# A change to a kernel

A Trainium2 kernel in Tile. Each change is traced through the code before it is run; then its result is given, and at the end why.

## The inputs

From the reference program:

~~~python
D_MODEL = 1024
BATCH = 1
SEQ = 256
DEPTH = 1
D_MIX = D_MODEL
MLSTM_HEADS = 4
MLSTM_DQK = D_MODEL // 16
MLSTM_DV = D_MODEL // 8
GDN_HEADS = 4
GDN_DK = D_MODEL // 8
GDN_DV = D_MODEL // 8
CONV_K = 4
CHUNK = 64
GATE_SOFTCAP = 15.0
ML_QK = MLSTM_HEADS * MLSTM_DQK
ML_V = MLSTM_HEADS * MLSTM_DV
GD_QK = GDN_HEADS * GDN_DK
GD_V = GDN_HEADS * GDN_DV
SPLIT_SIZES = (ML_QK, ML_QK, ML_V, ML_V, MLSTM_HEADS, MLSTM_HEADS,
               GD_QK, GD_QK, GD_V, GD_V, GDN_HEADS, GDN_HEADS)
SPLIT_OFFSETS = tuple(int(o) for o in np.cumsum(SPLIT_SIZES)[:-1])
D_IN_PROJ = int(sum(SPLIT_SIZES))
N_MEM = 256
XA_HEADS = 4
XA_DH = D_MODEL // XA_HEADS
N_EXPERTS = 32
TOP_K = 4
D_EXPERT = D_MODEL
SWIGLU_LIMIT = 7.0
SWIGLU_ALPHA = 1.702
MOE_BLOCK = 256
DEEPNORM_ALPHA = (2.0 * DEPTH) ** 0.25
DEEPNORM_BETA = (8.0 * DEPTH) ** -0.25
LN_EPS = 1e-5
NORM_EPS = 1e-6
kernel_name = 'hybrid_mlstm_gdn_memxattn_moe_deepnorm'
~~~

The reference program's inputs, by name, type and shape:

~~~text
x: float32 [1, 256, 1024]
mem: float32 [1, 256, 1024]
w_in: float32 [1, 1024, 3600]
mlstm_b_i: float32 [1, 4]
mlstm_b_f: float32 [1, 4]
mlstm_norm_w: float32 [1, 512]
gdn_conv_w: float32 [1, 4, 1536]
gdn_a_log: float32 [1, 4]
gdn_dt_bias: float32 [1, 4]
gdn_norm_w: float32 [1, 128]
w_out: float32 [1, 1024, 1024]
ln1_g: float32 [1, 1024]
ln1_b: float32 [1, 1024]
xa_wq: float32 [1, 1024, 1024]
xa_wk: float32 [1, 1024, 1024]
xa_wv: float32 [1, 1024, 1024]
xa_wo: float32 [1, 1024, 1024]
ln2_g: float32 [1, 1024]
ln2_b: float32 [1, 1024]
router_w: float32 [1, 1024, 32]
router_b: float32 [1, 32]
exp_w_gu: float32 [1, 32, 1024, 2048]
exp_b_gu: float32 [1, 32, 2048]
exp_w_down: float32 [1, 32, 1024, 1024]
exp_b_down: float32 [1, 32, 1024]
ln3_g: float32 [1, 1024]
ln3_b: float32 [1, 1024]
~~~

## The kernel

This version passes the check below. Parts that the changes do not touch are left out, as marked.

~~~python
import math
from contextlib import ExitStack
import concourse.bass as bass
import concourse.tile as tile
from concourse import mybir
from concourse.masks import make_identity
from concourse._compat import with_exitstack
F32 = mybir.dt.float32
F32R = mybir.dt.float32r
BF16 = mybir.dt.bfloat16
I32 = mybir.dt.int32
U32 = mybir.dt.uint32
# ... lines 13 to 15 left out
P = 128
D = 1024
KT = 8
T = 256
NH = 4
NE = 32
SLOTS = 64
ALPHA = 2.0 ** 0.25
LN_EPS = 1e-5
NORM_EPS = 1e-6
BIG = 1.0e30
OFF = 10000.0
# ... lines 28 to 34 stand in the diff
OVERFLOW_AT = 11
SLOTS2 = ("mth", "mtl", "kTh", "kTl", "vmh", "vml")
class Lanes:
    def __init__(self):
        self.now, self.lanes = 0.0, []
    def add(self, gen, delay=0.0):
        self.lanes.append([self.now + delay, gen])
    def run(self, main):
        blocked = None
        while True:
            lane = next((l for l in self.lanes if l[0] <= self.now), None)
            if lane is not None:
                self.step(lane)
            elif blocked is None or blocked():
# ... lines 49 to 66 left out
    def drain(self):
        while self.lanes:
            lane = min(self.lanes, key=lambda l: l[0])
# ... lines 70 to 84 left out
def kernel_body(
    ctx: ExitStack,
    tc: tile.TileContext,
    x, x_t, mem_t, w_in, small, mlstm_norm_w, gdn_norm_w, w_out, ln1_g, ln1_b, xa_wq, xa_wk, xa_wv, xa_wo, ln2_g, ln2_b, ln2_c,
# ... lines 89 to 92 left out
    slots=SLOTS,
):
# ... lines 95 to 97 left out
    cst = ctx.enter_context(tc.tile_pool(name="cst", bufs=1, side="left"))
    psp = ctx.enter_context(tc.tile_pool(name="psp", bufs=1, space=bass.MemoryType.PSUM))
    def psum(name):
        return psp.tile([P, 512], F32, tag="tr", name=name, bufs=2)
# ... lines 102 to 104 left out
    ident = cst.tile([P, P], F32, tag="ident", name="ident")
    make_identity(nc, ident)
    rings = [ctx.enter_context(tc.tile_pool(name="ring0", bufs=RINGS[0], side="left"))]
    taken2 = []
    def chunk(name, r=0):
        if r == 2:
            taken2.append(name)
            return at([P, 2048], SLOTS2[(len(taken2) - 1) % 6], name=name)
        return rings[r].tile([P, 2048], F32, tag=f"w{r}", name=name)
    com = ctx.enter_context(tc.tile_pool(name="com", bufs=1, side="left"))
# ... lines 115 to 118 left out
    def ct(shape, tag, dtype=F32, name=None, bufs=None):
        return com.tile(shape, dtype, tag=tag, name=name or tag, bufs=bufs)
    def wt(shape, tag, dtype=F32, name=None, bufs=None):
        return cw.tile(shape, dtype, tag=tag, name=name or tag, bufs=bufs)
    def ft(shape, tag, dtype=F32, name=None, bufs=None):
        return mix.tile(shape, dtype, tag=tag, name=name or tag, bufs=bufs)
    pin = tc.keep_in_program_order
    lanes = Lanes()
    x2d = ct([P, 2, D], "x")
# ... lines 128 to 138 stand in the diff
    nc.scalar.activation(junk0, junk0, AF.Tanh)
    pin(nc.scalar.dma_start(sml, small))
    gst = sml[:, 0:128].rearrange("p (k g c) -> p k g c", k=KT, g=4)
    convw = sml[:, 128:176].rearrange("p (j b) -> p j b", j=4)
    bcol = sml[:, 176:177]
    acol = sml[:, 177:178]
    mixed2 = wt([P, 2, D], "mixed")
# ... lines 146 to 165 stand in the diff
            if self.then is not None:
                self.then()
        def split(self, i):
            if self.parts[i] is not None:
                return
            n, w = (4, 256) if self.rows is None else (2, 512)
            both = wt([P, 2, n, w], "whl", F32R, bufs=3)
            hi, lo = both[:, 0], both[:, 1]
            src = self.tv[:, i * n:i * n + n]
            nc.scalar.activation(hi, src, AF.Copy)
            (nc.gpsimd if self.name in pool_split and i == 1 else nc.vector).tensor_sub(lo, src, hi)
            self.parts[i] = (hi, lo)
            done.add((self.name, i))
    pool_split = ("gk1", "mk0", "mq0", "gq0", "wk0", "wk1")
    def products(pieces):
        blocks, cuts = [], []
        for p in pieces:
            if p["blk"] not in blocks:
                blocks.append(p["blk"])
            if (p["blk"], p["part"]) not in cuts:
                cuts.append((p["blk"], p["part"]))
        loaded, cut, banks = [0], [0], {}
        def ahead(i):
# ... lines 189 to 192 left out
            while cut[0] < len(cuts) and cut[0] <= i + (2 if i else 1):
                blk, part = cuts[cut[0]]
                blk.split(part)
                cut[0] += 1
        for p in pieces:
            blk, i, fresh = p["blk"], cuts.index((p["blk"], p["part"])), False
            if p["ready"] is not None and not p["ready"]():
                ahead(i - 1)
                yield p["ready"]
            ahead(i)
            if p["key"] not in banks:
                banks[p["key"]], fresh = p["bank"]("pp_" + blk.name), True
            ps = banks[p["key"]]
            xh, xl = p["xs"]()
# ... lines 207 to 214 stand in the diff
                kx = k - p["kx"]
                if c is None:
                    o = ps[:, j * T:j * T + T]
                    a = (wh[:, k_, js], wl[:, k_, js], xh[:, kx, :], xl[:, kx, :])
                else:
                    o = ps
                    a = (xh[:, kx, js], xl[:, kx, js], wh[:, k_, :], wl[:, k_, :])
                nc.tensor.matmul(o, a[0], a[2], start=fresh, stop=False, skip_group_check=True)
                fresh = False
                nc.tensor.matmul(o, a[0], a[3], start=False, stop=False, skip_group_check=True)
# ... lines 225 to 234 stand in the diff
        return psp.tile([P, 512], F32, tag="pp", name=name, bufs=2)
    def sv(name):
        return psp.tile([P, 512], F32, tag="sv", name=name, bufs=4)
    def transpose_split(src, c, xs, bank=psum, qs=(0, 1), later=0.0):
        for q in qs:
            ps = bank("ps_tr")
            pv = ps.rearrange("p (k t) -> p k t", k=4)
            for i in range(4):
                k = q * 4 + i
                nc.tensor.transpose(pv[:, i, :], src[:, k * P:k * P + P], ident)
            nc.scalar.activation(xs[0][:, q * 4:q * 4 + 4, c * P:c * P + P], pv, AF.Copy)
# ... lines 246 to 248 left out
    def xs_pair(tag="xt"):
        return (ct([P, KT, T], tag + "h", F32R), ct([P, KT, T], tag + "l", F32R))
    def rsqrt(o, a, t):
        nc.vector.tensor_scalar(t.bitcast(I32), a.bitcast(I32), 1, None, ALU.logical_shift_right)
        nc.vector.tensor_scalar(o.bitcast(I32), t.bitcast(I32), -1.0, RSQRT_MAGIC, ALU.mult, ALU.add)
        for _ in range(3):
# ... lines 255 to 264 left out
    def bc2(m):
        return m.unsqueeze(1).to_broadcast([P, 2, P])
    def bc4(m):
        return m.unsqueeze(1).to_broadcast([P, NH, P])
    done = set()
    def wait(*flags):
        while not all(f in done for f in flags):
            yield 0.0, 0.4
    ti = ft([P, P], "r_f", I32, "ti")
# ... lines 274 to 312 left out
    nc.gpsimd.tensor_scalar(convw, convw, 0.5, None, ALU.mult)
    warm = sv("ps_warm")
    for _ in range(WARM):
        nc.tensor.matmul(warm[:, 0:P], ident, ident, start=True, stop=True)
    for q in range(4):
        qs = slice(2 * q, 2 * q + 2)
        pin(nc.scalar.activation(xs[0][:, qs, :], xt_in[:, qs, :], AF.Copy))
        pin(nc.vector.tensor_sub(xs[1][:, qs, :], xt_in[:, qs, :], xs[0][:, qs, :]))
# ... lines 321 to 329 stand in the diff
        pin(nc.scalar.activation(sgn[32:64], acol[32:64], AF.Exp))
        nc.vector.tensor_scalar(sgn[32:64], sgn[32:64], -1.0, None, ALU.mult)
        ps_g = psum("ps_g")
        for k in range(KT):
            for i, (a, b) in enumerate(((gph, xs[0]), (gph, xs[1]), (gpl, xs[0]))):
                nc.tensor.matmul(ps_g[:, 0:T], a[:, k].rearrange("p g c -> p (g c)"), b[:, k, :], start=(k == 0 and i == 0),
# ... lines 336 to 341 stand in the diff
        r_w = ft([64, T], "r_w")
        r_i = ft([32, T], "r_i")
        cum = ft([64, T], "cum")
# ... lines 345 to 351 stand in the diff
        yield 0.0, 1.5
        nc.scalar.activation(r_e, r_t, AF.Exp)
        nc.vector.tensor_scalar(r_w, r_e, 1.0, None, ALU.add)
        nc.scalar.activation(r_t, r_w, AF.Ln)
        nc.vector.scalar_tensor_tensor(r_e, r_w, -1.0, r_e, ALU.add, ALU.subtract)
        yield 0.0, 2.0
        nc.vector.tensor_tensor(r_t, r_t, r_e, ALU.subtract)
        nc.vector.scalar_tensor_tensor(r_t, r_f, 0.0, r_t, ALU.max, ALU.add)
        nc.vector.tensor_scalar(r_t, r_t, sgn, None, ALU.mult)
        for c in range(2):
            cs = slice(c * P, c * P + P)
            nc.vector.tensor_tensor_scan(cum[:, cs], ones_r, r_t[:, cs], 0.0, ALU.mult, ALU.add)
        nc.vector.tensor_copy(RD[32:64], cum[32:64])
        nc.vector.tensor_scalar(RC[32:64], cum[32:64, 0:P], cum[32:64, P - 1:P], -1.0, ALU.subtract, ALU.mult)
        nc.vector.scalar_tensor_tensor(RA[0:32], r_i, 15.0, cum[0:32], ALU.mult, ALU.subtract)
        nc.vector.tensor_tensor_scan(RD[0:32, 0:P], ones_r[0:32], RA[0:32, 0:P], 0.0, ALU.mult, ALU.max)
        cmi = ft([32, 1], "cmi")
        nc.vector.tensor_tensor(cmi, RD[0:32, P - 1:P], cum[0:32, P - 1:P], ALU.add)
# ... lines 370 to 376 stand in the diff
            nc.tensor.transpose(ps_c[:, c * 160:c * 160 + 64], RA[:, cs], ident[0:64, 0:64])
            nc.tensor.transpose(ps_c[:, c * 160 + 64:c * 160 + 128], RD[:, cs], ident[0:64, 0:64])
            nc.tensor.transpose(ps_c[:, c * 160 + 128:c * 160 + 160], RB[:, cs], ident[0:32, 0:32])
        nc.tensor.transpose(ps_c[:, 320:384], RC, ident[0:64, 0:64])
        nc.vector.tensor_copy(gc, ps_c[:, 0:384])
        nc.scalar.activation(kend, gc[:, 352:356], AF.Exp)
        for c in range(2):
            nc.scalar.activation(em[c], m_c[c], AF.Exp, scale=-1.0)
        nc.scalar.activation(eg1, gcum_c[1], AF.Exp)
        yield 0.7, 1.2
        done.add("gates")
# ... lines 388 to 402 left out
    def conv_silu(ps, blk, o):
        y = ft([P, T], "cv_y", bufs=2)
        s = ft([P, T], "cv_s", bufs=2)
        nc.scalar.activation(y, ps, AF.Copy, scale=convw[:, 3, blk:blk + 1])
        for sh in range(1, 4):
            nc.vector.scalar_tensor_tensor(y[:, sh:T], ps[:, 0:T - sh], convw[:, 3 - sh, blk:blk + 1], y[:, sh:T],
# ... lines 409 to 411 left out
    def post_k(hp):
        def lane(ps):
# ... lines 414 to 417 left out
            done.add(f"k{hp}")
            yield from wait("rk")
            pt = psum("ps_t")
            for j in range(2):
                nc.tensor.transpose(pt[:, j * P:j * P + P], kT[hp * 2 + j][:, 0:P], ident)
            yield 0.43, 0.2
            for j in range(2):
                h = hp * 2 + j
                nc.scalar.activation(k0[:, h, :], pt[:, j * P:j * P + P], AF.Copy, scale=kend[:, h:h + 1])
            done.add(f"kt{hp}")
        return lane
    def post_v(hp):
        def lane(ps):
# ... lines 431 to 437 left out
            yield from wait("rk")
            pt = psum("ps_t")
            ptv = pt.rearrange("p (j c f) -> p j c f", j=2, c=2)
            for j in range(2):
                for c in range(2):
                    nc.tensor.transpose(ptv[:, j, c, :], ys[j][:, c * P:c * P + P], ident)
            yield 0.86, 0.2
            for j in range(2):
                h = hp * 2 + j
                for c in range(2):
                    nc.scalar.activation(bv[c][:, h, :], ptv[:, j, c, :], AF.Copy, scale=rk[:, c, h:h + 1])
            yield 0.0, 0.8
            done.add(f"v{hp}")
        return lane
    def post_q(hp):
        def lane(ps):
            if not ps_q2:
                ps_q2.append(psum("ps_q2"))
            for j in range(2):
                h = hp * 2 + j
                conv_silu(ps[:, j * T:j * T + T], h, qT[h])
                sq = ft([P, T], "r_f", name="sq")
# ... lines 460 to 463 left out
            done.add(f"q{hp}")
            if hp == 1:
                q2 = ft([P, T], "r_f", name="q2")
                nc.vector.tensor_copy(q2, ps_q2[0][:, 0:T])
                yield 0.0, 0.6
                pt = psum("ps_t")
                for c in range(2):
                    nc.tensor.transpose(pt[:, c * P:c * P + P], q2[:, c * P:c * P + P], ident)
# ... lines 472 to 477 left out
    def gdn_prepare():
        yield from wait("gates")
        du_l, dl_l, pk_l = [], [], []
        for c in range(2):
            cs = slice(c * P, c * P + P)
            pg = sv("ps_gb")
            for h in range(NH):
                nc.tensor.matmul(pg[:, h * P:h * P + P], ident[0:64, 32 + h:33 + h].to_broadcast([64, P]), RD[:, cs],
# ... lines 486 to 489 left out
            for h in range(NH):
                gh = gcum_c[c][:, h:h + 1]
                nc.vector.scalar_tensor_tensor(dl[:, h, :], pg[:, h * P:h * P + P], gh, low_neg, ALU.subtract, ALU.subtract)
            nc.scalar.activation(dl, dl, AF.Exp, scale=-1.0)
            yield 0.0, 0.8
            for h in range(NH):
                gh = gcum_c[c][:, h:h + 1]
                nc.vector.scalar_tensor_tensor(du[:, h, :], pg[:, h * P:h * P + P], gh, up_neg, ALU.subtract, ALU.add)
# ... lines 498 to 503 left out
        yield from wait("k0", "k1")
        for c in range(2):
            cs = slice(c * P, c * P + P)
# ... lines 507 to 512 left out
            for h in range(NH):
                nc.vector.scalar_tensor_tensor(jk, pk[:, h * P:h * P + P], 1.0, ident, ALU.mult, ALU.mult,
# ... lines 515 to 525 left out
        for c in range(2):
            n4 = dl_l[c].rearrange("p (r a) s -> p r a s", a=2)
            pt = psum("ps_nt")
            for pr in range(2):
                nc.tensor.transpose(pt[:, pr * P:pr * P + P], n4[:, pr, 1, :], ident)
# ... lines 531 to 540 left out
        done.add("rk")
        yield from wait("q0", "q1")
        for h in range(NH):
            nc.gpsimd.tensor_tensor(qe[:, h, :], qe[:, h, :], qT[h][:, P:T], ALU.mult)
        for c in range(2):
            cs = slice(c * P, c * P + P)
# ... lines 547 to 552 left out
        done.add("qd")
    XY = [(ft([P, 2, 2, P], f"X{c}"), ft([P, 2, 2, P], f"Y{c}")) for c in range(2)]
    def solve_start():
        for c in range(2):
            for t in XY[c]:
                yield 0.0, 2.4
                nc.gpsimd.tensor_copy(t.rearrange("p a r s -> p (a r) s"), bc4(ident))
    def solve(c):
        nn = Nm[c]
        X, Y = XY[c]
        def diag(t, lv, pr=None):
            b = 2 ** lv
            n = P // (2 * b)
            v = t[:, 0, 0, :] if pr is None else t[:, 0, pr, :]
            part = list(v.ap[0])
            return bass.AP(tensor=v.tensor, offset=v.offset,
                           ap=[part, [2 * b, n if pr is not None else 2 * n], [2 * P + b, 2], [1, b]])
# ... lines 570 to 583 left out
        for lv in range(1, 7):
# ... lines 585 to 597 left out
            js = slice(64, P) if lv == 6 else slice(0, P)
# ... lines 599 to 604 left out
            for i, t in enumerate((X, Y)):
                if lv < 6:
                    nc.vector.tensor_tensor(diag(t, lv), diag(t, lv), packed(pu[:, i * T:i * T + T], lv), ALU.subtract)
                else:
                    nc.vector.tensor_tensor(t[:, 1, :, js], t[:, 1, :, js], pv[:, i, :, js], ALU.subtract)
            yield 0.86 if lv < 6 else 0.43, 0.2
        yield 0.0, 0.5
        done.add(f"um{c}")
# ... lines 613 to 618 left out
    def head_out(c, po_h, dn, gate, col0, hs, flags):
        k = len(hs)
# ... lines 621 to 624 left out
        for i in range(k):
            nc.scalar.activation(jk, po_h(i), AF.Square, scale=dn[:, i:i + 1], accum_out=ss[:, i:i + 1])
# ... lines 627 to 631 left out
        yield from wait(*flags)
        for i, h in enumerate(hs):
# ... lines 634 to 636 left out
    def gdn_states():
        yield from wait("um0", "v0", "v1", "kt0", "kt1")
# ... lines 639 to 645 left out
        nc.scalar.activation(vn0, v4(pv), AF.Copy)
# ... lines 647 to 650 left out
        nc.scalar.activation(s1, v4(pss), AF.Copy)
        yield 0.86, 0.6
        pp = sv("ps_p1")
        for h in range(NH):
            nc.tensor.matmul(pp[:, h * P:h * P + P], kT[h][:, P:T], s1[:, h, :], start=True, stop=True)
        yield 0.86, 0.1
        yield from wait("um1", "qd")
        for h in range(NH):
            nc.vector.scalar_tensor_tensor(rr[:, h, :], pp[:, h * P:h * P + P], nbeg[:, h:h + 1], bv[1][:, h, :],
# ... lines 660 to 667 left out
        nc.scalar.activation(vn1, v4(pv1), AF.Copy)
# ... lines 669 to 673 left out
        done.add("gdn_banks")
        yield 1.7, 0.1
        for c, po in enumerate((po0, po1)):
            yield from head_out(c, lambda i: po[:, i * P:i * P + P], rq[:, c, :], zg[c], 512, range(NH), (f"z{c}",))
            done.add(("gdn", c))
    def post_z(c):
        def lane(ps):
# ... lines 681 to 683 left out
            for h in range(2):
                hs = slice(h * 256, h * 256 + 256)
                t = ft([P, T], "cv_s", name="zt", bufs=2)
                nc.scalar.activation(t, ps[:, hs], AF.Tanh, scale=0.5)
                nc.vector.scalar_tensor_tensor(zg[c][:, hs], t, 1.0, zg[c][:, hs], ALU.add, ALU.mult)
            yield 0.0, 1.0
            done.add(f"z{c}")
# ... lines 691 to 693 left out
    mv = [ft([P, NH, P + 1], f"mv{c}") for c in range(2)]
    og = [ft([P, 512], f"og{c}") for c in range(2)]
    for c in range(2):
        nc.gpsimd.memset(mv[c][:, :, P:P + 1], 1.0)
    def post_mt(dst, sc, flag):
        def lane(ps):
            nc.scalar.activation(dst.rearrange("p j t -> p (j t)"), ps, AF.Copy, scale=sc)
            yield 0.0, 0.6
            done.add(flag)
        return lane
    def post_mv(c):
        def lane(ps):
            nc.scalar.activation(mv[c][:, :, 0:P], v4(ps), AF.Copy)
            yield 0.0, 0.6
            done.add(f"mv{c}")
        return lane
    def post_mo(c):
        def lane(ps):
            if c == 0:
                nc.gpsimd.tensor_scalar(mnw, mnw, 0.5, None, ALU.mult)
            nc.scalar.activation(og[c], ps, AF.Tanh, scale=0.5)
            nc.vector.scalar_tensor_tensor(og[c], og[c], 1.0, mnw, ALU.add, ALU.mult)
            yield 0.0, 1.0
            done.add(f"mo{c}")
        return lane
    def mlstm_pair(hp):
        yield from wait("gates", "mq", "mk", "mv0", "mv1", *((("ml0", 0), ("ml0", 1)) if hp else ()))
        sds = []
        pcm = sv("ps_cm")
        for j in range(2):
            h = hp * 2 + j
            nc.tensor.matmul(pcm[:, j * T:j * T + T], ident[0:64, h:h + 1].to_broadcast([64, P]), RD, start=True, stop=True)
# ... lines 726 to 728 left out
            nc.vector.scalar_tensor_tensor(sd[:, 0, :], cm[:, 0:P], u_c[0][:, h:h + 1], up_neg, ALU.subtract, ALU.subtract)
            nc.vector.tensor_scalar(sd[:, 1, :], cm[:, P:T], uB0_c[:, h:h + 1], None, ALU.subtract)
            nc.vector.scalar_tensor_tensor(sd[:, 2, :], cm[:, P:T], u_c[1][:, h:h + 1], up_neg, ALU.subtract, ALU.subtract)
            nc.scalar.activation(sd, sd, AF.Exp, scale=-1.0)
            sds.append(sd)
        psts = [sv("ps_st"), sv("ps_st")]
        for s0 in range(2):
            for j, pst in enumerate(psts):
                rows = slice(j * 64, j * 64 + 64)
                nc.tensor.matmul(pst[:, s0 * T:s0 * P + T], mkT[rows, hp, s0 * P:s0 * P + P], mqT[rows, hp, s0 * P:T],
# ... lines 739 to 745 left out
        for j in range(2):
            h = hp * 2 + j
            nc.tensor.matmul(pov[0][:, j, :], sds[j][:, 0, :], mv[0][:, h, :], start=True, stop=True)
            nc.tensor.matmul(pov[1][:, j, :], sds[j][:, 1, :], mv[0][:, h, :], start=True, stop=False)
            nc.tensor.matmul(pov[1][:, j, :], sds[j][:, 2, :], mv[1][:, h, :], start=False, stop=True)
        yield 1.3, 0.2
        for c in range(2):
# ... lines 753 to 759 left out
            yield from head_out(c, lambda i: pov[c][:, i, 0:P], dn, og[c], 0, (hp * 2, hp * 2 + 1), (f"mo{c}",))
            done.add((f"ml{hp}", c))
    ms = []
    def mixed_transposed(q, flags):
        for c in range(2):
            yield from wait(*[(f, c) for f in flags])
            if not ms:
                ms.append(rings[0].tile([P, KT, T], F32R, tag="w0", name="msh"))
                ms.append(msl)
            yield from transpose_split(mixed[c], c, ms, qs=(q,))
        yield 0.0, 0.6
        done.add(("mixed", q))
# ... lines 772 to 780 left out
    def piece(blk, part, key, k0, xs_, c=None, kx=0, after=None, ready=None, bank=pp, fine=False):
        jobs.append(dict(blk=blk, part=part, key=key, k0=k0, xs=xs_, c=c, kx=kx, after=after, ready=ready, bank=bank, fine=fine))
    def job(src, c0, name, xs_, post, ready=None, then=None, bank=pp):
        blk = Block(src, c0, name, then)
        for i in range(2):
            piece(blk, i, blk, 4 * i, xs_, after=post if i else None, ready=None if i else ready, bank=bank)
    def wide(blk, xs_, c, part, after=None, **kw):
        last = blk.rows == 1 and part == 1
        piece(blk, part, (id(blk.src), blk.c0, c), blk.rows * 4 + part * 2, xs_, c, after=after if last else None, **kw)
    def wide_job(src, c0, name, xs_, post, then=None, bank=pp):
# ... lines 791 to 797 stand in the diff
        nc.sync.dma_start(mnw, mlstm_norm_w.to_broadcast([P, 512]))
        nc.sync.dma_start(gnw, gdn_norm_w.to_broadcast([P, P]))
        nc.sync.dma_start(x2d, x[0].rearrange("(c p) f -> p c f", p=P))
        for src, tag in ((ln1_g, "lng"), (ln1_b, "lnb")):
            norm_1.append(ct([P, D], tag))
            nc.sync.dma_start(norm_1[-1], src.to_broadcast([P, D]))
    of_x = {}
    for j in range(2):
        of_x[f"gk{j}"] = C_GK + j * 256, post_k(j)
        of_x[f"gv{j}"] = C_GV + j * 256, post_v(j)
        of_x[f"gq{j}"] = C_GQ + j * 256, post_q(j)
    of_x["gz"] = C_GZ, post_z
    of_x["mv"] = C_MLV, post_mv
    of_x["mo"] = C_MLO, post_mo
    of_x["mk0"] = C_MLK, post_mt(mkT, 1.0, "mk")
    of_x["mq0"] = C_MLQ, post_mt(mqT, 0.125, "mq")
    for i, n in enumerate(ORDER.split()):
        c0, post = of_x[n]
        (job if len(n) == 3 else wide_job)(
            w_in, c0, n, lambda: xs, post,
            then=loads_between if n == "gq0" else None)
    def post_res(jp, st, c):
        def lane(ps):
            for j in (2 * jp, 2 * jp + 1):
                js = slice(j * 256, j * 256 + 256)
# ... lines 823 to 825 left out
                done.add(("res", id(st), j, c))
            yield 0.0, 1.4
        return lane
    def layer_norm(c, st, gb, flag):
        yield from wait(*[("res", id(st), j, c) for j in range(4)])
        mv_ = ct([P, 2], "ln_mv", bufs=2)
        va = ct([P, 1], "ln_va", bufs=2)
        rs = ct([P, 1], "ln_rs", bufs=2)
        rt = ct([P, 1], "ln_rt", bufs=2)
        nc.vector.bn_aggr(mv_, st[:, c].rearrange("p a b -> p (a b)"))
        nc.vector.tensor_scalar(va, mv_[:, 1:2], LN_EPS, None, ALU.add)
# ... lines 837 to 840 left out
        for q in range(2):
            qs = slice(q * 512, q * 512 + 512)
            nc.vector.scalar_tensor_tensor(o[:, qs], o[:, qs], mv_[:, 0:1], g[:, qs], ALU.subtract, ALU.mult)
            nc.vector.scalar_tensor_tensor(o[:, qs], o[:, qs], rs, b[:, qs], ALU.mult, ALU.add)
            yield 0.0, (3.0, 6.0)[q]
        done.add((flag, c))
    st1 = ct([P, 2, 4, 6], "ln_st")
    wouts = [[Block(w_out, jp * 512, f"wout{hf}{jp}", rows=hf) for jp in range(2)] for hf in range(2)]
    for hf in range(2):
        for jp in range(2):
            flag = ("mixed", 1) if hf else "gdn_banks" if jp else ("mixed", 0)
            for part in range(2):
                for c in range(2):
                    wide(wouts[hf][jp], lambda: ms, c, part, post_res(jp, st1, c), ready=(lambda f: lambda: f in done)(flag),
                         bank=sv if jp else pp)
# ... lines 856 to 859 left out
    rings.append(ctx.enter_context(tc.tile_pool(name="ring1", bufs=RINGS[1], side="right", reuse_waits="tile")))
    rings.append(None)
    att = ctx.enter_context(tc.tile_pool(name="att", bufs=1, side="right", reuse_waits="tile"))
    def at(shape, tag, dtype=F32, name=None, bufs=None):
        return att.tile(shape, dtype, tag=tag, name=name or tag, bufs=bufs)
    loads = [("gu", 0, k) for k in range(KT - 2)]
    for e in range(1, n_experts):
        loads += [("gu", e, k) for k in range(KT)]
# ... lines 868 to 874 left out
    def prefetch(n):
        while n_loaded[0] < min(n, len(loads)):
            kind, e, i = loads[n_loaded[0]]
            t = chunk(f"{kind}{e}_{i}", slot_of[n_loaded[0] % len(slot_of)])
# ... lines 879 to 882 left out
            elif e < n_experts - 1:
                nc.sync.dma_start(t.rearrange("p (k f) -> p k f", k=2),
                                  exp_w_down[0, e, i * 256:i * 256 + 256, :].rearrange("(k p) f -> p k f", p=P))
            else:
                tv = t.rearrange("p (k f) -> p k f", k=KT)
                src = exp_w_down[0, e].rearrange("(k p) f -> p k f", p=P)[:, :, i * 256:i * 256 + 256]
                for ks in (slice(0, 4), slice(4, 8)) if i == 3 else (slice(0, KT),):
                    nc.sync.dma_start(tv[:, ks], src[:, ks])
    jobs = []
    kTm = [at([P, KT, T], t, F32R) for t in ("kTh", "kTl")]
    mem_sb = chunk("mem").rearrange("p (k t) -> p k t", k=KT)
    nc.sync.dma_start(mem_sb, mem_t.rearrange("(k p) t -> p k t", p=P))
    mts = (at([P, KT, T], "mth", F32R), at([P, KT, T], "mtl", F32R))
    vm = [at([P, 2, D], t, F32R) for t in ("vmh", "vml")]
# ... lines 897 to 899 left out
    for q in range(2):
        qs = slice(q * 4, q * 4 + 4)
        nc.scalar.activation(mts[0][:, qs, :], mem_sb[:, qs, :], AF.Copy)
        nc.vector.tensor_sub(mts[1][:, qs, :], mem_sb[:, qs, :], mts[0][:, qs, :])
    def x1_transposed():
        for c in range(2):
            yield from wait(("x1", c))
            tap("x1", x_sb[c], slice(c * P, c * P + P))
            if c == 0:
                xs1.extend(xs_pair())
            yield from transpose_split(x_sb[c], c, xs1, later=0.8)
        yield 0.0, 0.6
        done.add("x1t")
    def in_parts(parts, ps):
        nc.scalar.activation(parts[0], ps, AF.Copy)
        nc.vector.tensor_sub(parts[1], ps, parts[0])
# ... lines 916 to 918 left out
    def post_km(j):
        def lane(ps):
            in_parts([a[:, 2 * j:2 * j + 2, :].rearrange("p j t -> p (j t)") for a in kTm], ps)
            yield 0.0, 0.6
            done.add(f"km{j}")
        return lane
    def post_vm(jp):
        def post(c):
            def lane(ps):
                in_parts([a[:, c, jp * 512:jp * 512 + 512] for a in vm], ps)
                yield 0.0, 0.6
                done.update((f"vm{2 * jp}{c}", f"vm{2 * jp + 1}{c}"))
            return lane
        return post
    def post_qm(h):
        def lane(ps):
            done.add(f"q{h}")
# ... lines 936 to 943 left out
            done.add(f"s{h}")
# ... lines 945 to 950 left out
            for c in range(2):
                nc.scalar.activation(pr[:, c, :], ps_s[:, c * T:c * T + T], AF.Exp, bias=mx[:, c:c + 1], scale=1.0 / 16.0,
# ... lines 953 to 958 left out
            pt = psum("ps_t")
            ptv = pt.rearrange("p (m t) -> p m t", m=2)
            for c in range(2):
                for m in range(2):
                    nc.tensor.transpose(ptv[:, m, c * P:c * P + P], pr[:, c, m * P:m * P + P], ident)
            yield 0.86, 0.2
            pT = [at([P, 2, T], "pT", F32R, bufs=2) for _ in range(2)]
            in_parts(pT, ptv)
            yield 0.0, 1.4
            yield from wait(f"vm{h}0", f"vm{h}1")
# ... lines 969 to 975 left out
            if not oth:
                for t in ("mixed", "otl"):
                    both = wt([P, 2, 4, T], t, F32R, "oth")
                    oth.append((both[:, 0], both[:, 1]))
            hi, lo = (a[:, h % 2 * 2:h % 2 * 2 + 2, :] for a in oth[h // 2])
            nc.scalar.activation(hi, pov, AF.Copy)
            nc.vector.tensor_sub(lo, pov, hi)
            yield 0.0, 1.2
            done.add(f"o{h}")
        return lane
    for j in range(4):
        job(xa_wk, j * 256, f"wk{j}", lambda: mts, post_km(j), bank=sv)
    for jp in range(2):
        wide_job(xa_wv, jp * 512, f"wv{jp}", lambda: mts, post_vm(jp), bank=sv)
# ... lines 990 to 998 left out
        for part in range(2):
# ... lines 1000 to 1004 left out
        for jp, part in ((0, 1), (1, 0), (1, 1)):
            piece_xo(1, jp, c, part)
    def slots_free():
        yield from wait("x1t", *[f"vm{h}{c}" for h in range(NH) for c in range(2)])
        prefetch(RINGS[1] + EARLY + 2)
        yield from wait("q3")
# ... lines 1011 to 1013 left out
        yield from wait("s0", "s1", "s2", "s3")
        prefetch(RINGS[1] + EARLY + 4)
        for n, flags in ((5, (("wxo01", 0), ("wxo01", 1))), (7, ("o0", "o1", "o2", "o3")),
                         (8, (("wxo10", 0), ("wxo10", 1))), (9, (("wxo11", 0), ("wxo11", 1)))):
            yield from wait(*flags)
# ... lines 1019 to 1033 left out
    before = at([P, P], "before")
    ones1 = at([P, 1], "ones1")
    nc.gpsimd.memset(before, 1.0)
    nc.gpsimd.memset(ones1, 1.0)
    nc.gpsimd.affine_select(before, before, pattern=[[1, P]], compare_op=ALU.is_gt, fill=0.0, base=0, channel_multiplier=-1)
# ... lines 1039 to 1046 left out
    eps = at([P, 1], "eps")
    pl, px0, n_l = [], [], [0, 0]
    def router_start():
        nc.gpsimd.memset(eps, LN_EPS)
        gb = at([P, 2, T], "pr", name="gb", bufs=2)
        part = at([P, 2, NE], "lgs", name="part")
# ... lines 1053 to 1062 left out
    def logits(c, j):
        yield from wait(("res", id(st2), j, c))
# ... lines 1065 to 1078 left out
    def norm2(c):
        o, hs = x_sb[c], [slice(h * 512, h * 512 + 512) for h in range(2)]
        yield from wait(("res", id(st2), 3, c))
# ... lines 1082 to 1105 left out
        if c == 0:
            yield from wait("norm2")
# ... lines 1108 to 1114 left out
        if c == 1:
            yield from wait(("rank", 0))
# ... lines 1117 to 1154 left out
    rings.append(ctx.enter_context(tc.tile_pool(name="ring3", bufs=RINGS[3], side="left", reuse_waits="tile")))
# ... lines 1156 to 1216 left out
    acc = []
    def gates_transposed():
        pgt = psum("ps_gt")
        for c in range(2):
            nc.tensor.transpose(pgt[0:64, c * P:c * P + P], G[:, c].rearrange("p a e -> p (a e)"), ident)
# ... lines 1222 to 1224 left out
    def acc_start():
        acc.extend([sv(f"acc{c}{h}") for h in range(2)] for c in range(2))
        for c in range(2):
            for h in range(2):
                pin(nc.tensor.matmul(acc[c][h], GT[h * 32:h * 32 + 32, c * P:c * P + P], bdn[h * 32:h * 32 + 32, :],
                                     start=True, stop=False, skip_group_check=True))
    def acc_residual():
        for c in range(2):
            for h in range(2):
                nc.tensor.matmul(acc[c][h], idal, x_sb[c][:, h * 512:h * 512 + 512], start=False, stop=False,
                                 skip_group_check=True)
    def gather(p):
# ... lines 1237 to 1240 left out
        banks = [psum("ps_x0"), psum("ps_x1")]
# ... lines 1242 to 1245 left out
    def scatter_weights(rk, gh, gp):
# ... lines 1247 to 1250 left out
        ps = psum("ps_gp")
        for c in range(2):
            nc.tensor.transpose(ps[:, c * P:c * P + P], og_[:, c].rearrange("p a s -> p (a s)"), ident)
# ... lines 1254 to 1257 left out
    def gate_up(sel, xe, w, fills={}, in_order=False):
        pgu = [psp.tile([P, 512], F32, tag="pp", name=n, bufs=2) for n in ("ps_glu", "ps_lin")]
        bs = at([P, 2, T], "pT", F32R, "bs", bufs=2)[:, 0]
        nc.scalar.activation(bs.rearrange("p (q s) -> p q s", q=4), sel.unsqueeze(2).to_broadcast([P, 4, 64]), AF.Copy)
        for k in range(KT):
            wk = w(k)
            for i in range(2):
                for h in range(2):
                    c0 = i * 1024 + h * 512
                    first = nc.tensor.matmul(pgu[i][h * 64:h * 64 + 64, :], xe[:, k, :], wk[:, c0:c0 + 512],
                                             start=(k == 0), stop=False, skip_group_check=True)
                    if in_order and k == 0:
                        pin(first)
            if k in fills:
                fills[k]()
        for i in range(2):
            for n, bias in enumerate((bgh, bgl)):
                nc.tensor.matmul(pgu[i], bs[:, i * P:i * P + P], bias, start=False, stop=(n == 1), skip_group_check=True)
        if not act:
            ay = ct([P, 2, D], "xtl", name="ay")
            act.extend((ct([P, 4, 512], "xth", name="glu"), ay[:, 0].rearrange("p (j c s) -> p j c s", j=2, c=4),
# ... lines 1279 to 1281 left out
        nc.scalar.activation(th, gl, AF.Tanh, scale=0.851)
# ... lines 1283 to 1285 left out
    def act_transposed(b):
        ps = psum("ps_at")
        pv = ps.rearrange("p (c s) -> p c s", c=4)
        for c in range(4):
            nc.tensor.transpose(pv[:, c, :], act[0][:, 2, c * P:c * P + P], ident)
        nc.scalar.activation(act[1][:, b], pv, AF.Copy)
    def scatter_pair(gps):
        for c in range(2):
            for h in range(2):
                nc.tensor.matmul(acc[c][h], gps[h][:, c * P:c * P + P], act[2][:, h, :], start=False, stop=False,
                                 skip_group_check=True)
    def rows_of(b, h):
        return slice((h ^ b) * 64, (h ^ b) * 64 + 64)
    def down_rows(b, w, y=None, final=False):
        py = psum("ps_y")
        for kt in range(KT):
            f, c = kt // 4, kt % 4
            wk = w(kt // 2) if kt % 2 == 0 else wk
            for h in range(2):
# ... lines 1305 to 1307 left out
                nc.tensor.matmul(o.rearrange("p (i c) -> p i c", i=4) if final else o, act[1][:, b, c, f * 64:f * 64 + 64], wh,
                                 start=(kt == 0), stop=(kt == KT - 1), skip_group_check=True)
        if y is None:
            nc.vector.tensor_copy(act[2][rows_of(b, 0), 0, :], py[rows_of(b, 0), :])
            nc.scalar.activation(act[2][rows_of(b, 1), 1, :], py[rows_of(b, 1), :], AF.Copy)
# ... lines 1313 to 1316 left out
    def gate_up_of(e, **kw):
        gate_up(ident[:, 4 * e:4 * e + 4], xe_t[e // 2 % 2][:, :, e % 2 * 64:e % 2 * 64 + 64], w_of("gu", e), **kw)
    def norm_row(i, h):
        ps = psum("ps_gb")
        nc.tensor.matmul(ps, ident[0:8, 2 * i + h:2 * i + h + 1].to_broadcast([8, P]), act[0][0:8, 3], start=True, stop=True)
        return ps
    def rows_of_norm3(i):
        for h in range(2):
            nc.scalar.activation(gb3[:, i, h * 512:h * 512 + 512], norm_row(i, h), AF.Copy)
# ... lines 1326 to 1333 left out
    def overflow(p):
        spare = [chunk(f"ov_w{i}", slot_of[(n_loaded[0] + i) % len(slot_of)]) for i in range(2)]
        for t in spare:
            nc.sync.dma_start(t[0:1, :], gu_src(0, 0)[0:1, :])
        def w_chunk(src, i):
            t = spare[i % 2]
            nc.gpsimd.dma_start(t if len(src.shape) == 2 else t.rearrange("p (k f) -> p k f", k=2), src)
            return t
        cnt_v = nc.values_load(cnt_i, min_val=0, max_val=T)
        with tc.If(cnt_v > SLOTS):
            with tc.For_i(0, n_experts) as e:
# ... lines 1345 to 1350 left out
                nc.vector.tensor_copy(bs0, ident[:, bass.ds(e * 4, 4)])
                for rnd in range(1, T // SLOTS):
# ... lines 1353 to 1355 left out
                    ps = psum("ps_x")
                    for c in range(2):
                        nc.vector.tensor_scalar(ohr[:, c], iom, rk_[:, c:c + 1], None, ALU.is_equal)
                        gather_tile(ps, c, ohr, 0, KT)
                    xe2 = xe_t[p % 2][:, :, 0:64]
                    nc.scalar.activation(xe2, ps.rearrange("p (k s) -> p k s", k=KT), AF.Copy)
# ... lines 1362 to 1370 left out
                    for c in range(2):
                        for h in range(2):
                            nc.tensor.matmul(acc[c][h], gp2[h * 64:h * 64 + 64, c * P:c * P + P], y2[h * 64:h * 64 + 64, :],
# ... lines 1374 to 1381 left out
    for p in range(n_pairs):
# ... lines 1383 to 1388 left out
        if p == 0:
            for i, src in enumerate((ln3_g, ln3_b, ln2_g, ln2_b)):
                nc.sync.dma_start(act[0][2 * i:2 * i + 2, 3, :], src[0].rearrange("(h f) -> h f", h=2))
# ... lines 1392 to 1400 left out
        if not final:
            if p == 1:
                norm2_end(0)
                gate_up_of(b, fills={1: lambda: norm2_end(1), 6: acc_residual})
            elif p:
                gate_up_of(b)
            gather(p + 1)
            weights_half(p, 0)
            down_rows(0, w_of("dn", a))
            weights_half(p, 1)
            act_transposed(1)
# ... lines 1412 to 1418 stand in the diff
                fills[4 + i] = lambda i=i: rows_of_norm3(i)
            gate_up_of(b, fills=fills)
    def down_columns(i):
        cs = slice(i * P, i * P + P)
        w = weights["dn", last, i].rearrange("p (k h f) -> p k h f", k=KT, h=2)
        rows = [rows_of(1, h) for h in range(2)]
        py = [psum("ps_y"), pp("ps_y")]
        for kt in range(KT):
            f, c = kt // 4, kt % 4
            for h in range(2):
                nc.tensor.matmul(py[h][rows[h], 0:P], act[1][:, 1, c, f * 64:f * 64 + 64], w[:, kt, h, :],
                                 start=(kt == 0), stop=(kt == KT - 1), skip_group_check=True)
        nc.vector.tensor_copy(act[2][rows[0], 0, cs], py[0][rows[0], 0:P])
        nc.scalar.activation(act[2][rows[1], 1, cs], py[1][rows[1], 0:P], AF.Copy)
    def scatter_columns(i):
        for h in range(2):
            c0 = i % 2 * 256 + h * P
            for c in range(2):
                nc.tensor.matmul(acc[c][i // 2][:, c0:c0 + P], gps[h][:, c * P:c * P + P], act[2][:, h, i * P:i * P + P],
                                 start=False, stop=(i % 2 == 1 and h == 1), skip_group_check=True)
    def stats_columns(i):
        for c in range(2):
            nc.vector.bn_stats(st3[:, c, i, :], acc[c][i // 2][:, i % 2 * 256:i % 2 * 256 + 256])
    down_rows(0, w_of("dn", last - 1), final=True)
    act_transposed(1)
    st3 = act[0][:, 0, 0:48].rearrange("p (c n s) -> p c n s", c=2, n=4)
    mv3 = mt([P, 2, 2], "mv3")
# ... lines 1446 to 1483 stand in the diff
_OUTS = [((1, 256, 1024), 'float32')]
def _layouts(inputs):
    import numpy as _np
    a = {n: _np.asarray(v) for n, v in inputs.items()}
    w = a["w_in"][0]
    a["x_t"] = a["x"][0].T
    a["mem_t"] = a["mem"][0].T
    gates = [w[:, c:c + NH] for c in (C_IF + NH, C_BA + NH, C_IF, C_BA)]
    g = _np.stack(gates, axis=1).reshape(KT, P, NH * NH).transpose(1, 0, 2).reshape(P, -1)
# ... lines 1493 to 1496 left out
    a["ln2_c"] = _np.stack([a["ln2_g"][0], a["ln2_b"][0]]).reshape(2, KT, P).transpose(2, 0, 1)
    a["small"] = _np.concatenate([g, conv, cols], axis=1)
    return {n: _np.ascontiguousarray(a[n]) for n in _INS}
def kernel(**inputs):
# ... lines 1501 to 1503 left out
    from concourse import mybir as _mybir
    from concourse.bass_utils import run_bass_kernel_spmd as _run
    nc = _bacc.Bacc("TRN2", target_bir_lowering=False, num_devices=1)
    arrays, args = {}, []
    for name, a in _layouts(inputs).items():
        arrays[f"in_{name}_dram"] = a
        args.append(nc.dram_tensor(f"in_{name}_dram", a.shape, _mybir.dt.from_np(a.dtype), kind="ExternalInput").ap())
    for i, (shape, dtype) in enumerate(_OUTS):
        dt = _mybir.dt.from_np(_np.dtype(dtype))
        args.append(nc.dram_tensor(f"out_{i}_dram", shape, dt, kind="ExternalOutput").ap())
# ... lines 1514 to 1518 left out
~~~

## The check

Each version is built for the chip and then run in the instruction-level simulator with its race detector on. The run must end, and the outputs must be finite and agree with the reference within bounds. A version can fail by a data race, a semaphore race, a deadlock, NaN or inf, wrong values, a read of memory that it has not written, or a refusal by the build. The simulator fills memory that was never written with NaN and refuses most reads of bytes that still belong to an earlier tile. Tile gives a tile its slot at its first write; tiles of one tag take their slots in the order in which the code first writes them, while other ready work may be reordered; a deadlock over slots is found when the kernel is built. The race detector takes semaphore waits and drains, with what follows from them, as order. Queue order serves between TensorE's matmuls and transposes, except in the row-tile case below; on another engine it does not order a compute instruction's write after an earlier compute instruction's read, whatever the distance. It also counts as data races, when nothing orders them, two engines on one PSUM bank and 32-partition quadrant, reads included; two matmuls from different row tiles of one tiling mode into one bank and quadrant; and two Pool instructions in which different Q7 cores both read or both write the same 16 partitions, the cores being counted from each operand's start partition. A wait on an engine's compute instruction covers its earlier compute instructions. Most reads of SBUF or PSUM bytes last written under another tensor's name are refused, padding included.

## Change 1, to the kernel above

~~~diff
--- before.py
+++ after.py
@@ -28,7 +28,7 @@
 RSQRT_MAGIC = 1597463007.0
 C_MLQ, C_MLK, C_MLV, C_MLO = 0, 256, 512, 1024
 C_IF, C_GQ, C_GK, C_GV, C_GZ, C_BA = 1536, 1544, 2056, 2568, 3080, 3592
-ORDER = "gk0 mv gk1 mk0 mq0 gq0 gv0 mo gv1 gq1 gz"
+ORDER = "mv gk0 gk1 mk0 mq0 gq0 gv0 mo gv1 gq1 gz"
 RINGS = (6, 3, 6, 5)
 WARM = 10
 EARLY = 3
@@ -128,11 +128,12 @@
     x_sb = [x2d[:, c, :] for c in range(2)]
     xs = (ct([P, KT, T], "xth", F32R), ct([P, KT, T], "xtl", F32R))
     xt_in = chunk("xt_in").rearrange("p (k t) -> p k t", k=KT)
-    gk0_in = chunk("gk0_in").rearrange("p (k c) -> p k c", k=KT)
+    mv0_in = chunk("mv0_in").rearrange("p (k c) -> p k c", k=4)
     for q in range(4):
         qs, rows = slice(2 * q, 2 * q + 2), slice(q * 256, q * 256 + 256)
         nc.sync.dma_start(xt_in[:, qs, :], x_t[rows, :].rearrange("(k p) t -> p k t", p=P))
-        nc.sync.dma_start(gk0_in[:, qs, :], w_in[0, rows, C_GK:C_GK + 256].rearrange("(k p) c -> p k c", p=P))
+        if q < 2:
+            nc.sync.dma_start(mv0_in[:, qs, :], w_in[0, rows, C_MLV:C_MLV + 512].rearrange("(k p) c -> p k c", p=P))
     sml = ft([P, 178], "sml")
     junk0 = ft([P, 1], "junk0")
     nc.vector.memset(junk0, 0.0)
@@ -146,20 +147,22 @@
     msl = wt([P, KT, T], "otl", F32R, "msl")
     gphl = wt([P, 2, KT, 4, 32], "whl", F32R, "gphl", bufs=3)
     gph, gpl = gphl[:, 0], gphl[:, 1]
-    gk0_parts = [wt([P, 2, 4, 256], "whl", F32R, "gk0hl", bufs=3) for _ in range(2)]
+    mv0_parts = [wt([P, 2, 2, 512], "whl", F32R, "mv0hl", bufs=3) for _ in range(2)]
     nc.gpsimd.memset(gph.bitcast(F32), 0.0)
     nc.gpsimd.memset(gpl.bitcast(F32), 0.0)
     class Block:
         def __init__(self, src, c0, name, then=None, rows=None):
             self.src, self.c0, self.name, self.then, self.rows = src, c0, name, then, rows
-            self.parts = [(t[:, 0], t[:, 1]) for t in gk0_parts] if name == "gk0" else [None, None]
+            self.parts = [(t[:, 0], t[:, 1]) for t in mv0_parts] if name == "mv0" else [None, None]
         def load(self):
-            if self.name == "gk0":
+            if self.name == "mv0":
                 return
             if self.rows is not None:
                 self.tv = chunk(self.name).rearrange("p (k c) -> p k c", k=4)
-                nc.sync.dma_start(self.tv, self.src[0, self.rows * 512:self.rows * 512 + 512, self.c0:self.c0 + 512]
-                                  .rearrange("(k p) c -> p k c", p=P))
+                for ks in (slice(0, 2), slice(2, 4)) if self.name == "mv1" else (slice(0, 4),):
+                    r0 = self.rows * 512
+                    nc.sync.dma_start(self.tv[:, ks], self.src[0, r0 + ks.start * P:r0 + ks.stop * P, self.c0:self.c0 + 512]
+                                      .rearrange("(k p) c -> p k c", p=P))
             else:
                 self.tv = chunk(self.name).rearrange("p (k c) -> p k c", k=KT)
                 nc.sync.dma_start(self.tv, self.src[0, :, self.c0:self.c0 + 256].rearrange("(k p) c -> p k c", p=P))
@@ -207,8 +210,6 @@
             wh, wl = blk.parts[p["part"]]
             c = p["c"]
             steps = [(j, k_) for j in ((0, 1) if c is None else (c,)) for k_ in range(4 if c is None else 2)]
-            if blk.name == "gk0":
-                steps.sort(key=lambda v: v[1])
             for n, (j, k_) in enumerate(steps):
                 js = slice(j * P, j * P + P)
                 k = p["k0"] + k_
@@ -225,10 +226,11 @@
                 nc.tensor.matmul(o, a[1], a[2], start=False, stop=(k == KT - 1), skip_group_check=True)
                 if p["fine"]:
                     yield 0.65
-                elif blk.name == "gk0":
-                    yield 0.35
+                elif blk.name == "mv0":
+                    yield 0.65
                 elif n == 3 or len(steps) == n + 1:
                     yield 1.28
+            done.add(("product", blk.name, p["part"]))
             if p["after"] is not None:
                 lanes.add(p["after"](ps), 0.3)
     def pp(name):
@@ -321,9 +323,10 @@
         if q == 0:
             pin(nc.scalar.activation(gph[:, :, :, 0:4], gst, AF.Copy))
             pin(nc.vector.tensor_sub(gpl[:, :, :, 0:4], gst, gph[:, :, :, 0:4]))
-        hi, lo = (gk0_parts[q // 2][:, i, q % 2 * 2:q % 2 * 2 + 2] for i in range(2))
-        pin(nc.scalar.activation(hi, gk0_in[:, qs, :], AF.Copy))
-        pin(nc.vector.tensor_sub(lo, gk0_in[:, qs, :], hi))
+        if q < 2:
+            hi, lo = (mv0_parts[q][:, i] for i in range(2))
+            pin(nc.scalar.activation(hi, mv0_in[:, qs, :], AF.Copy))
+            pin(nc.vector.tensor_sub(lo, mv0_in[:, qs, :], hi))
     def gates():
         pin(nc.vector.tensor_scalar(b15, bcol, 1.0 / 15.0, None, ALU.mult))
         nc.vector.memset(sgn[0:32], -1.0)
@@ -336,6 +339,7 @@
                                  stop=(k == KT - 1 and i == 2))
             if k % 2:
                 yield 0.7, (1.4 if k < KT - 1 else 0.3)
+        yield from wait(("mv1", 1))
         r_f = ft([64, T], "r_f")
         r_t = ft([64, T], "r_t")
         r_e = ft([64, T], "r_e")
@@ -345,7 +349,7 @@
         nc.scalar.activation(r_f[0:32], ps_g[0:32, 0:T], AF.Tanh, bias=b15[0:32], scale=1.0 / 15.0)
         nc.scalar.activation(r_i, ps_g[64:96, 0:T], AF.Tanh, bias=b15[64:96], scale=1.0 / 15.0)
         nc.scalar.activation(RA[32:64], ps_g[96:128, 0:T], AF.Tanh, scale=0.5)
-        nc.vector.tensor_scalar(r_f[32:64], ps_g[32:64, 0:T], bcol[32:64], None, ALU.add)
+        pin(nc.vector.tensor_scalar(r_f[32:64], ps_g[32:64, 0:T], bcol[32:64], None, ALU.add))
         nc.vector.tensor_scalar(r_f[0:32], r_f[0:32], -15.0, None, ALU.mult)
         nc.vector.tensor_scalar(RA[32:64], RA[32:64], 0.5, 0.5, ALU.mult, ALU.add)
         nc.vector.scalar_tensor_tensor(r_t, r_f, -1.0, r_f, ALU.mult, ALU.min)
@@ -370,7 +374,7 @@
         nc.vector.tensor_tensor_scan(RD[0:32, P:T], ones_r[0:32], RA[0:32, P:T], cmi, ALU.mult, ALU.max)
         nc.vector.tensor_tensor(RB, RD[0:32], cum[0:32], ALU.add)
         nc.vector.tensor_scalar(RC[0:32], RA[0:32, 0:P], cum[0:32, P - 1:P], None, ALU.add)
-        yield 0.0, 4.5
+        yield from wait(("product", "gk1", 0))
         ps_c = psum("ps_c")
         for c in range(2):
             cs = slice(c * P, c * P + P)
@@ -791,7 +795,7 @@
         for r in range(2):
             blk = Block(src, c0, f"{name}{r}", then if r else None, rows=r)
             order = [(c, i) for c in range(2) for i in range(2)]
-            for c, part in order if bank is pp and r == 0 else [(c, i) for i, c in order]:
+            for c, part in order if bank is pp and r == 0 and name != "mv" else [(c, i) for i, c in order]:
                 wide(blk, xs_, c, part, post(c), bank=bank)
     norm_1 = []
     def loads_between():
@@ -1412,7 +1416,7 @@
             if p == OVERFLOW_AT:
                 overflow(p)
         else:
-            gb3 = rings[0].tile([P, 2, D], F32, tag="w0", name="gb3")
+            gb3, o3 = (rings[0].tile([P, 2, D], F32, tag="w0", name=n) for n in ("gb3", "o3"))
             fills = {}
             for i in range(2):
                 fills[2 + i] = lambda i=i: weights_half(p, i)
@@ -1446,38 +1450,47 @@
     va3, rs3, rt3, nm3, nr3, sd3 = (mt([P, 2, 1], n) for n in ("va3", "rs3", "rt3", "nm3", "nr3", "sd3"))
     nc.ordered = {"gpsimd", "tensor", "vector", "scalar"}
     nc.scalar.activation(junk, eps, AF.Sqrt)
+    hs = [slice(h * 512, h * 512 + 512) for h in range(2)]
+    def scaled(c):
+        nc.vector.tensor_tensor(o3[:, c, hs[0]], acc[c][0], gb3[:, 0, hs[0]], ALU.mult)
     down_columns(0)
     for i in range(1, 4):
         down_columns(i)
         scatter_columns(i - 1)
         stats_columns(i - 1)
+        if i > 1:
+            scaled(i - 2)
     scatter_columns(3)
+    shift = [pp("ps_sh"), psum("ps_sh")]
+    for c in range(2):
+        nc.tensor.matmul(shift[c], ones1[0:1].to_broadcast([1, P]), gb3[0:1, 1, hs[0]], start=True, stop=False)
     stats_columns(3)
     for c in range(2):
         nc.vector.bn_aggr(mv3[:, c, :], st3[:, c].rearrange("p a b -> p (a b)"))
+    nc.vector.tensor_scalar(va3, mv3[:, :, 1:2], LN_EPS, None, ALU.add)
+    nc.scalar.activation(sd3, mv3[:, :, 1:2], AF.Sqrt, bias=eps)
     nc.vector.tensor_scalar(nm3, mv3[:, :, 0:1], -1.0, None, ALU.mult)
-    nc.vector.tensor_scalar(va3, mv3[:, :, 1:2], LN_EPS, None, ALU.add)
-    o3 = ct([P, 2, D], "xth", name="o3")
-    hs = [slice(h * 512, h * 512 + 512) for h in range(2)]
-    def store(c, h):
-        (nc.sync, nc.scalar)[h].dma_start(out[0, c * P:c * P + P, hs[h]], o3[:, c, hs[h]])
-    nc.scalar.activation(sd3, mv3[:, :, 1:2], AF.Sqrt, bias=eps)
-    for h in range(2):
-        nc.scalar.activation(o3[:, 0, hs[h]], acc[0][h], AF.Identity, bias=nm3[:, 0])
-        nc.gpsimd.tensor_tensor(o3[:, 0, hs[h]], o3[:, 0, hs[h]], gb3[:, 0, hs[h]], ALU.mult)
-    nc.vector.scalar_tensor_tensor(o3[:, 1, hs[0]], acc[1][0], mv3[:, 1, 0:1], gb3[:, 0, hs[0]], ALU.subtract, ALU.mult)
+    def centred(c):
+        nc.vector.scalar_tensor_tensor(o3[:, c, hs[1]], acc[c][1], mv3[:, c, 0:1], gb3[:, 0, hs[1]], ALU.subtract, ALU.mult)
+    def finish(c, h):
+        nc.vector.scalar_tensor_tensor(o3[:, c, hs[h]], o3[:, c, hs[h]], rs3[:, c], gb3[:, 1, hs[1]] if h else shift[c],
+                                       ALU.mult, ALU.add)
+        (nc.sync, nc.scalar)[c].dma_start(out[0, c * P:c * P + P, hs[h]], o3[:, c, hs[h]])
+    centred(0)
     rsqrt_from(rs3, va3, sd3, rt3)
     nc.vector.tensor_tensor(nr3, nm3, rs3, ALU.mult)
-    nc.scalar.activation(o3[:, 1, hs[1]], acc[1][1], AF.Identity, bias=nr3[:, 1], scale=rs3[:, 1])
-    nc.vector.scalar_tensor_tensor(o3[:, 1, hs[0]], o3[:, 1, hs[0]], rs3[:, 1], gb3[:, 1, hs[0]], ALU.mult, ALU.add)
-    store(1, 0)
-    nc.vector.scalar_tensor_tensor(o3[:, 0, hs[0]], o3[:, 0, hs[0]], rs3[:, 0], gb3[:, 1, hs[0]], ALU.mult, ALU.add)
-    store(0, 0)
-    nc.vector.tensor_tensor(o3[:, 1, hs[1]], o3[:, 1, hs[1]], gb3[:, 0, hs[1]], ALU.mult)
-    nc.gpsimd.tensor_tensor(o3[:, 1, hs[1]], o3[:, 1, hs[1]], gb3[:, 1, hs[1]], ALU.add)
-    nc.vector.scalar_tensor_tensor(o3[:, 0, hs[1]], o3[:, 0, hs[1]], rs3[:, 0], gb3[:, 1, hs[1]], ALU.mult, ALU.add)
-    store(0, 1)
-    store(1, 1)
+    pn = psum("ps_nr")
+    nr_row = act[0][0:1, 0, 64:64 + T]
+    for c in range(2):
+        nc.tensor.transpose(pn[0:1, c * P:c * P + P], nr3[:, c, :], ident)
+    nc.scalar.activation(nr_row, pn[0:1, 0:T], AF.Copy)
+    for c in range(2):
+        nc.tensor.matmul(shift[c], nr_row[:, c * P:c * P + P], gb3[0:1, 0, hs[0]], start=False, stop=True)
+    finish(0, 1)
+    centred(1)
+    finish(1, 1)
+    finish(0, 0)
+    finish(1, 0)
 _INS = ['x', 'x_t', 'mem_t', 'w_in', 'small', 'mlstm_norm_w', 'gdn_norm_w', 'w_out', 'ln1_g', 'ln1_b', 'xa_wq',
         'xa_wk', 'xa_wv', 'xa_wo', 'ln2_g', 'ln2_b', 'ln2_c', 'router_w', 'router_b', 'exp_w_gu', 'exp_b_gu', 'exp_w_down',
         'exp_b_down', 'ln3_g', 'ln3_b']
~~~

### Trace

1. Diff inventory.
- `ORDER`: mv now precedes gk0.
- Preload: `mv0_in` (tag w0, [P,4,512]) takes `gk0_in`'s place, with two DMAs instead of four.
- `mv0_parts`: two [P,2,2,512] tiles in tag whl, bufs 3. `load` splits the mv1 DMA in two.
- `products`: the gk0 sort is gone, the mv0 yields change, and flag ("product", name, part) is added.
- Startup splits: q<2 only.
- `gates`: waits on ("mv1",1) and ("product","gk1",0), and one DVE read of `ps_g` is pinned.
- `wide_job`: piece order for mv.
- Tail: `o3` moves from tag xth to ring0 w0. `scaled` is new, and so are the PSUM tiles `shift` (one pp, one tr) and `pn` (tr), the row `nr_row` in `act[0]`, and the finish order.

2. Preload bytes. `rows` for q=0,1 are 0:256 and 256:512, and `mv0_in[:, 0:2]` and `[:, 2:4]` receive 2 k-blocks of 512 columns each. The chunk is 4*512 = 2048, so it is full. `hi, lo = (mv0_parts[q][:, i] ...)` are [P,2,512], matching `mv0_in[:, qs, :]`. `split` would make the same shape for `rows` not None, since n,w = 2,512. Block "mv0" has rows=0 and name f"{name}{r}", so both parts are preset and `load` returns. The name is exact because mv goes through `wide_job` (two letters).

3. Is gk0 now loaded and split? It is an ordinary `job`: `load` fills `tv` as [P,8,256] and `split` makes [P,2,4,256]. Ring0 tile order is xt_in, mv0_in, mv1, gk0, ...; the count per product equals the earlier xt_in, gk0_in, mv0, mv1. Each whl tile is 2048 words, so the space is unchanged.

4. mv1 DMA: r0=512. The first slice takes rows 512:768 into tv[:,0:2], the second rows 768:1024 into tv[:,2:4]. For other blocks slice(0,4) gives r0 to r0+512, the old range.

5. Pieces for mv. `order` is (0,0),(0,1),(1,0),(1,1); read as (i,c), the pieces are c0p0, c1p0, c0p1, c1p1 for r=0, then the same for r=1. Keys are (id(src), c0, c), so two pp banks, each with one `fresh` start. k runs 0,1 then 2,3, then 4..7, with stop at 7. `last` is rows 1, part 1, so each c posts once. gk0's bank is the third pp tile and needs post_mv(0)'s read, which depends only on finished products. That is no cycle.

6. Could whl slots lock? The tiles in first-write order are gphl and two mv0 parts. Piece 0 has cut index 0, and `cut[0] <= 0+1` covers only the preset parts. Piece 2 has index 1: cuts 2 and 3 (mv1 p0, p1) are split. mv1 p0 and mv1 p1 each need a slot of whl: gphl's is freed by the `ps_g` matmuls, and mv0_parts[0]'s by its two readers c0p0 and c1p0, which are already written. Cut 4 (gk0 p0) at index 2 needs one more slot, and mv0_parts[1], read by c0p1 and c1p1, both earlier, can give it. With the old order c1p0 would come after the split, and the changed condition avoids that.

7. Does `gates` wait on something needing `gates`? Its gphl matmuls stand above `yield from wait(("mv1", 1))`, so gphl's release is not behind the flag. ("mv1",1) is added by `done.add((self.name, i))`, since mv1 is not preset. ("product","gk1",0) comes from the main generator, and no `of_x` job passes a `ready`. gk1's pp bank is the fourth tile and needs post_mv(1), not gates. Post_k waits for "rk" only after its conv, and `ps` is an argument of that conv; lines 414 to 417 are left out. Both flags arrive.

8. Tag r_f is shared by ti, gates' r_f and post_q's sq and q2. gq0 is after gk1, mk0 and mq0, so sq follows r_f in code. ps_g stays longer in a tr bank; the next printed tr user in this stretch is ps_c from the same lane, leaving the second slot. The pinned DVE read takes its inputs only from ps_g and bcol, and no earlier pinned vector instruction depends on it.

9. gk0 without its sort: j0 k0..3, then j1 k0..3, in one bank, with `fresh` once. The j1 columns have clear bits after the first start, so their first matmul overwrites. That is the documented single-first_mm idiom of the Trainium skill's "PSUM — Partial Sum Buffer". Part 1 accumulates on set bits.

10. o3 slot. w0 has 6 slots. gb3 is first written at fills[4], o3 at `scaled(0)`, in that order. The fourth ring's share of the last loads depends on slot_of, which is left out. Even if all four chunks of dn last sat in w0, gb3 and o3 make 6, and the other tiles are gate_up or earlier dn weights whose matmuls stand earlier on PE. No later w0 tile is printed. This closes without a cycle.

11. `scaled` timing. At i=2: down_columns(2), scatter_columns(1), stats(1), scaled(0). acc[0][0] takes i//2==0, i.e. scatters 0 and 1, both written. At i=3 scaled(1) reads acc[1][0], also complete; scatter 2 and 3 target acc[c][1]. The operands are one PSUM and one SBUF, legal on DVE.

12. PSUM for the tail. Tr tiles: ps_y(2), ps_y(3), shift[1], pn. shift[1] takes ps_y(2)'s slot and pn takes ps_y(3)'s, each freed by a DVE copy. pp: shift[0] likewise after ps_y(2)'s ACT copy. acc holds the four sv banks: 2+2+4 = 8. pn and the shifts do not share a bank, so ACT's read of pn does not meet the shift matmuls.

13. Shift operands. `ones1[0:1].to_broadcast([1, P])` is K=1, M=128; the rhs gb3[0:1,1,hs0] is [1,512], one bank. ones1 was memset in the att pool, which is still in use by `bs`; a later tile of that tag is not printed. The second matmul has K=1 from nr_row at partition 0: the same row tile, start=False after a start=True over the same columns, so it adds. Could the open group trip a check? ps_g is likewise open across yields to other banks.

14. nr_row. Transposes of nr3[:, c, :] ([P,1]) give pn[0:1, 0:128] and [128:256]. The second one's bit clear leaves data alone. ACT copies 256 values into act[0][0:1,0,64:320]; st3 is columns 0:48 and act[0] has 512 there. There is no overlap, and the same tile name covers write and read.

15. Arithmetic. shift = beta + (-mean*rs)*gamma; finish(c,0) gives acc*gamma*rs + shift, the layer norm. hs1: (acc-mean)*gamma*rs + beta. gb3 row i=0 is ln3_g and i=1 ln3_b, and every row is a broadcast, so row 0 serves. va3, sd3 and nm3 precede `rsqrt_from` and nr3. All four (c,h) stores occur.

16. Ordered-mode cycles? DVE: nr3, finish(0,1), centred(1), finish(1,1), finish(0,0), finish(1,0). PE: scatter 3, the beta matmuls, transposes (after nr3), gamma matmuls (after ACT's copy). ACT's copy precedes its DMA issues, which come with finish(1,1) and finish(1,0). Nothing points backward.

17. Weighing. No certain fault is found. The riskiest accesses are the two K=1 matmuls into shift, closed by the `start=True` / `start=False, stop=True` pair on the same row tile, and the o3 slot, closed by step 10's count. The unseen slot_of and lines 189 to 192 leave some doubt. The forecast is a pass.

Verdict before the run: it passes the check (chance of passing: 82 in 100).

### Result

The version passed the check. It also gave the right result on a Trainium2 chip.

## Why change 1 passed

A near version deadlocked:

~~~text
DeadlockException: Deadlock detected!
Tile o3_7345 (needed by I-7418, InstTensorTensor from kernel.py::83) is waiting for a slot of tag 'xth' of pool 'com' (bufs=1); all of that tag's slots are held by glu_3276.
If the tiles on a line above must be live at the same time, raise bufs= for their tag or give some of them another tag.
  line 1528, in kernel: with _tile.TileContext(nc) as tc:
~~~

From that version to this one:

~~~diff
--- before.py
+++ after.py
@@ -1417,5 +1417,5 @@
                 overflow(p)
         else:
-            gb3 = rings[0].tile([P, 2, D], F32, tag="w0", name="gb3")
+            gb3, o3 = (rings[0].tile([P, 2, D], F32, tag="w0", name=n) for n in ("gb3", "o3"))
             fills = {}
             for i in range(2):
@@ -1451,5 +1451,4 @@
     nc.ordered = {"gpsimd", "tensor", "vector", "scalar"}
     nc.scalar.activation(junk, eps, AF.Sqrt)
-    o3 = ct([P, 2, D], "xth", name="o3")
     hs = [slice(h * 512, h * 512 + 512) for h in range(2)]
     def scaled(c):
~~~

The easiest place to break is the first write of `o3`. `scaled` now writes it inside the `down_columns` loop, by `nc.vector.tensor_tensor(o3[:, c, hs[0]], acc[c][0], ...)`. At that point the tile `glu`, which is `act[0]` with tag `xth` of `com`, is still in use. `st3` is a view of `act[0]`, so later `stats_columns` calls write it and `bn_aggr` reads it. The last `act_transposed` input also lives there, and now `nr_row` is written and read there after the statistics.

The near version kept `o3 = ct([P, 2, D], "xth", name="o3")`. The message says `o3_7345`, needed by an `InstTensorTensor` (likely the first `scaled`), waits for the one slot of `xth`, held by `glu_3276`. The release of `glu` needs accesses written after that instruction, and `nc.ordered` includes "vector", so the wait closes on itself.

The line `gb3, o3 = (rings[0].tile(... tag="w0" ...))` takes `o3` out of that tag. The build and run then completed. The kernel before the change also had `o3` in `xth`, but its first write, an `AF.Identity` activation, came after both `bn_aggr` calls, and no `nr_row` existed.

The rule comes from the message and the check text: a tile gets its slot at its first write, and `bufs=1` holds one live tile.

The trace in hindsight. The forecast was right. Steps 10 and 11 placed `o3` in `w0` and its first write at `scaled(0)`; step 14 saw `st3` and `nr_row` in `act[0]`. No step joined them to say why `xth` would deadlock. Step 10 is false for `gb3`: "matmuls stand earlier on PE". `gb3` is first written at fills[4], while `down_rows(0, w_of("dn", last - 1), final=True)` and the gate_up matmuls for k = 5 to 7 stand later; the words hold only for `o3`. Step 10 also rested on the left-out `slot_of`; the pass settles that the slots suffice. Step 7 rested partly on left-out conv lines, and step 6 on the left-out start of `ahead`; the pass settles both. The chip result settles the K=1 matmuls into `shift`.

To carry over. When a change moves a tile's first write earlier, or adds a later use of the tile that holds its `bufs=1` tag, check that every access of the holder, views such as `st3` and `nr_row` included, stands before that first write; otherwise, with the engines kept in order as here, raise `bufs` for the tag, give the new tile another tag with a free slot, or put its first write after those accesses.
